# A change to a kernel

A Trainium2 kernel in Tile. Each change is traced through the code before it is run; then its result is given, and at the end why.

## The inputs

From the reference program:

~~~python
D_MODEL = 1024
BATCH = 1
SEQ = 256
DEPTH = 2
PL_DIM = 256
EPS = 1e-6
A_WIDTH = 512
A_GROUPS = 8
CONV_W = 3
SB_HEADS = 8
SB_HEAD_DIM = 64
SB_WIDTH = SB_HEADS * SB_HEAD_DIM
Q_BLOCK = 128
IN_EVEN = 3 * A_WIDTH + 3 * SB_WIDTH
MIX_EVEN = A_WIDTH + SB_WIDTH
C_WIDTH = 2048
C_GROUPS = 8
C_GROUP_DIM = C_WIDTH // C_GROUPS
CHUNK = 128
N_GROUPS = 4
EXP_PER_GROUP = 8
N_EXPERTS = N_GROUPS * EXP_PER_GROUP
TOP_K = 2
D_EXPERT = 256
N_EVEN = (DEPTH + 1) // 2
N_ODD = DEPTH // 2
kernel_name = "hybrid_conv_stickbreak_gmlp_hmoe"
_drawn_inputs = setup_inputs
def setup_inputs(seed: int = 0) -> dict:
    key = jax.random.key(seed)
    ks = jax.random.split(key, 24)
    D = D_MODEL
    return {
        "x": _nrm(ks[0], (BATCH, SEQ, D), 1.0),
        "p": _nrm(ks[1], (DEPTH, BATCH, SEQ, PL_DIM), 1.0),
        "norm_mix": _gain(ks[2], (DEPTH, D)),
        "norm_ffn": _gain(ks[3], (DEPTH, D)),
        "norm_pl": _gain(ks[4], (DEPTH, D)),
        "final_norm": _gain(ks[5], (D,)),
        "w_in_even": _nrm(ks[6], (N_EVEN, D, IN_EVEN), D ** -0.5),
        "conv_w_even": _nrm(ks[7], (N_EVEN, CONV_W, A_WIDTH), CONV_W ** -0.5),
        "w_out_even": _nrm(ks[8], (N_EVEN, MIX_EVEN, D), MIX_EVEN ** -0.5),
        "w_in_odd": _nrm(ks[9], (N_ODD, D, 2 * C_WIDTH), D ** -0.5),
        "g_v_odd": _gain(ks[10], (N_ODD, C_WIDTH)),
        "w_s_odd": _nrm(ks[11], (N_ODD, C_GROUPS, CHUNK, CHUNK), CHUNK ** -0.5),
        "b_s_odd": 1.0 + _nrm(ks[12], (N_ODD, C_GROUPS, CHUNK), 0.02),
        "w_out_odd": _nrm(ks[13], (N_ODD, C_WIDTH, D), C_WIDTH ** -0.5),
        "router_c": _nrm(ks[14], (DEPTH, D, N_GROUPS), D ** -0.5),
        "router_c_b": _nrm(ks[15], (DEPTH, N_GROUPS), 0.01),
        "router_f": _nrm(ks[16], (DEPTH, D, N_EXPERTS), D ** -0.5),
        "router_f_b": _nrm(ks[17], (DEPTH, N_EXPERTS), 0.01),
        "moe_w1": _nrm(ks[18], (DEPTH, N_EXPERTS, D, D_EXPERT), D ** -0.5),
        "moe_w3": _nrm(ks[19], (DEPTH, N_EXPERTS, D, D_EXPERT), D ** -0.5),
        "moe_w2": _nrm(ks[20], (DEPTH, N_EXPERTS, D_EXPERT, D), D_EXPERT ** -0.5),
        "w_pe": _nrm(ks[21], (DEPTH, PL_DIM, D), PL_DIM ** -0.5),
        "w_pg": _nrm(ks[22], (DEPTH, D, D), D ** -0.5),
    }
def setup_inputs(seed=0):
    import zlib
    import numpy as np
    out = dict(_drawn_inputs(seed))
    spreads = {}
    factors = {'norm_pl': 34.405,
     'final_norm': 7.271,
     'g_v_odd': 25.588,
     'b_s_odd': 17.959,
     'router_c_b': 24.66,
     'router_f_b': 3.669}
    for name, (base, spread) in spreads.items():
        noise = np.random.default_rng([zlib.crc32(name.encode()), seed]).standard_normal(out[name].shape)
        drawn = base * np.exp(spread * noise) if base else spread * noise
        out[name] = __import__('jax').numpy.asarray(drawn.astype(out[name].dtype))
    for name, factor in factors.items():
        out[name] = (out[name] * factor).astype(out[name].dtype)
    return out
~~~

## The kernel

This version passes the check below. Parts that the changes do not touch are left out, as marked.

~~~python
from contextlib import ExitStack
import concourse.bass as bass
import concourse.tile as tile
from concourse import mybir
from concourse.bass import ds
F32 = mybir.dt.float32
F32R = mybir.dt.float32r
BF16 = mybir.dt.bfloat16
I32 = mybir.dt.int32
AF = mybir.ActivationFunctionType
ALU = mybir.AluOpType
AX = mybir.AxisListType
P = 128
T = 256
D = 1024
KD = 8
EPS = 1e-6
NG = 4
EPG = 8
NE = 32
# ... lines 21 to 27 stand in the diff
BIG_BUFS = 6
OVER_AT = 20
def body(tc, x, p, norm_mix, norm_ffn, norm_pl, final_norm,
         w_in_even, conv_w_even, w_out_even,
         w_in_odd, g_v_odd, w_s_odd, b_s_odd, w_out_odd,
         router_c, router_c_b, router_f, router_f_b,
         moe_w1, moe_w3, moe_w2, w_pe, w_pg, out, stop=None):
    nc = tc.nc
    ctx = ExitStack()
    cp = ctx.enter_context(tc.tile_pool(name="cp", bufs=1))
    rawp = ctx.enter_context(tc.tile_pool(name="rawp", bufs=RAW_BUFS))
    whp = ctx.enter_context(tc.tile_pool(name="whp", bufs=2))
    bigp = ctx.enter_context(tc.tile_pool(name="bigp", bufs=BIG_BUFS))
    ap_ = ctx.enter_context(tc.tile_pool(name="actp", bufs=2))
    sp_ = ctx.enter_context(tc.tile_pool(name="smallp", bufs=2))
    pp = ctx.enter_context(tc.tile_pool(name="pp", bufs=2, space=bass.MemoryType.PSUM))
    def f(a):
        return a.bitcast(F32)
    def psum(name, tag="mm", dt=F32):
        n = 1024 if tag == "y" else 512
# ... lines 48 to 56 stand in the diff
    def small(name, shape, dt=F32):
        return sp_.tile(shape, dt, name=name, tag=name)
    loads, units = [], []
    pos = {"load": 0, "split": 0, "take": 0}
    raws = {}
    def add_load(srcs, b):
        loads.append((srcs, b))
        return len(loads) - 1
    def add_chunk(src, b, eng="a", parts=1):
        n = 2048 // b
        if parts == 1:
            li = add_load([(src, 0)], b)
        else:
            st = n // parts
            li = add_load([(src[:, i * st:(i + 1) * st, :], i * st) for i in range(parts)], b)
        units.append((b, [(li, slice(i * (n // parts), (i + 1) * (n // parts)),
                           slice(i * (n // parts), (i + 1) * (n // parts)), slice(0, b))
                          for i in range(parts)], eng))
# ... lines 75 to 85 left out
    def emit_split(i):
        b, pieces, eng = units[i]
        emit_loads(max(pc[0] for pc in pieces) + 1)
        wh = whp.tile([P, 2048], F32R, name="wh", tag="wh", bufs=WH_BUFS)
        wl = whp.tile([P, 2048], F32R, name="wl", tag="wl", bufs=WL_BUFS)
        wh = wh.rearrange("p (a b) -> p a b", b=b)
        wl = wl.rearrange("p (a b) -> p a b", b=b)
        for li, rs, ds_, cs in pieces:
            src = raws[li][:, rs, :]
# ... lines 95 to 100 left out
    def take():
        i = pos["take"]
        pos["take"] += 1
        while pos["split"] < min(i + 1 + AHEAD, len(units)):
            emit_split(pos["split"])
            pos["split"] += 1
        last = max(pc[0] for pc in units[i][1])
        emit_loads(last + RAW_BUFS)
        return done.pop(i)
    def col_chunk(w, c0, **kw):
        add_chunk(w[:, c0:c0 + 256].rearrange("(k p) n -> p k n", p=P), 256, **kw)
    def row_chunks(w, c0, **kw):
        v = w[:, c0:c0 + 512].rearrange("(k p) n -> p k n", p=P)
        for k0 in (0, 4):
            add_chunk(v[:, k0:k0 + 4, :], 512, **kw)
    def out_chunk(w, kt, **kw):
        add_chunk(w.rearrange("(k p) n -> p k n", p=P)[:, kt:kt + 2, :], D, **kw)
    def moe_units(li):
        def w13(w, e):
            return add_load([(w[li, e].rearrange("(p k) n -> p k n", k=KD), 0)], DE)
        def half(l1, l3, k0):
            s = slice(k0, k0 + 4)
            units.append((512, [(l1, s, slice(0, 4), slice(0, DE)),
                                (l3, s, slice(0, 4), slice(DE, 2 * DE))], "a"))
        for e in range(NE + 1):
            if e < NE:
                l1 = w13(moe_w1, e)
                l3 = w13(moe_w3, e)
                half(l1, l3, 0)
                half(l1, l3, 4)
# ... lines 131 to 137 stand in the diff
    for i in range(2):
        for c0 in (0, 1024, 512):
            col_chunk(wi, c0 + 256 * i, eng="d")
# ... lines 141 to 149 stand in the diff
    for b in range(4):
        row_chunks(w_in_odd[0], 2048 + 512 * b)
    col_chunk(w_in_odd[0], 0)
    for i in range(8):
        if i < 7:
            col_chunk(w_in_odd[0], 256 * (i + 1), eng="d")
        out_chunk(w_out_odd[0], 2 * i, eng="d")
    layer_units(1)
    def mm3(ps, xh, xl, wh, wl, start, stop):
        nc.tensor.matmul(ps, xh, wh, start=start, stop=False)
# ... lines 160 to 174 stand in the diff
                   allow_small_or_imprecise_dtypes=True)
    ident = cp.tile([P, P], F32, name="ident")
    nc.vector.tensor_scalar(ident, jp, 0.0, None, op0=ALU.is_equal)
    mhalf = cp.tile([P, 2], F32, name="mhalf")
    nc.vector.memset(mhalf, -0.5)
    ident_r = cp.tile([P, P], F32R, name="ident_r")
    nc.vector.tensor_copy(ident_r, ident)
    ident_b = cp.tile([P, P], BF16, name="ident_b")
    nc.vector.tensor_copy(ident_b, ident)
    negmask = cp.tile([P, P], BF16, name="negmask")
    nc.vector.tensor_scalar(negmask, jp, 0.0, NEG, op0=ALU.is_le, op1=ALU.mult)
    negtri = cp.tile([P, P], F32, name="negtri")
    nc.vector.tensor_scalar(negtri, jp, 0.0, -1.0, op0=ALU.is_le, op1=ALU.mult)
    negones = cp.tile([P, P], F32, name="negones")
    nc.vector.memset(negones, -1.0)
    upper_b = cp.tile([P, P], BF16, name="upper_b")
    nc.vector.tensor_scalar(upper_b, jp, 0.0, None, op0=ALU.is_gt)
    ones_b = cp.tile([P, P], BF16, name="ones_b")
    nc.vector.memset(ones_b, 1.0)
    causal = cp.tile([P, P], F32, name="causal")
    nc.vector.tensor_scalar(causal, jp, 0.0, None, op0=ALU.is_ge)
    slots = cp.tile([P, NG, P], F32, name="slots")
    nc.gpsimd.iota(slots, pattern=[[256, NG], [1, P]], base=0, channel_multiplier=0,
                   allow_small_or_imprecise_dtypes=True)
    desc = cp.tile([P, 2, 8], F32, name="desc")
    nc.gpsimd.iota(desc, pattern=[[0, 2], [-1, 8]], base=8, channel_multiplier=0,
                   allow_small_or_imprecise_dtypes=True)
    gbase = cp.tile([P, 2, NG], F32, name="gbase")
    nc.gpsimd.iota(gbase, pattern=[[0, 2], [256, NG]], base=0, channel_multiplier=0,
# ... lines 204 to 215 stand in the diff
        nc.gpsimd.dma_start(wr[:, :, NG:36], router_f[li].rearrange("(p k) n -> p k n", k=KD))
# ... lines 217 to 234 stand in the diff
        def rows(self):
            ps = psum("rb", "mm")
            for tt in range(2):
                nc.tensor.transpose(ps[:, tt * P:(tt + 1) * P],
                                    self.r[:, tt:tt + 1].to_broadcast([P, P]), ident)
            rb = act("rbc", [P, T])
            nc.vector.tensor_copy(rb, ps[:, 0:T])
            return rb
    def rstd_of(a, b):
        r = small("rstd", [P, 2])
        e = small("msq", [P, 2])
# ... lines 246 to 264 stand in the diff
        for c in range(2):
            o = ps[:, c * T:(c + 1) * T]
            s = slice(c * P, (c + 1) * P)
            for k in range(KD):
                nc.tensor.matmul(o, wh[:, k, s], xH[:, k, :], start=(k == 0), stop=False)
                nc.tensor.matmul(o, wh[:, k, s], xL[:, k, :], start=False, stop=False)
                nc.tensor.matmul(o, wl[:, k, s], xH[:, k, :], start=False, stop=(k == KD - 1))
        return ps.rearrange("p (c t) -> p c t", t=T)
    def proj_rows(xH, xL, tag="mm"):
        pss = [psum("pr", tag) for _ in range(2)]
        for i in range(2):
            wh, wl = take()
            for tt in range(2):
                s = slice(tt * P, (tt + 1) * P)
                for k in range(4):
                    kk = 4 * i + k
                    mm3(pss[tt], xH[:, kk, s], xL[:, kk, s], wh[:, k, :], wl[:, k, :],
                        kk == 0, kk == KD - 1)
        return pss
    def out_acc(ps, ys, first, last):
        wh, wl = take()
        for tt in range(2):
            s = slice(tt * P, (tt + 1) * P)
            for n in range(2):
                c = slice(n * 512, (n + 1) * 512)
                for j, (yH, yL) in enumerate(ys):
                    mm3(ps[tt][:, c], yH[:, s], yL[:, s], wh[:, j, c], wl[:, j, c],
                        first and j == 0, last and j == 1)
    def add_h(ps, tt, n):
        c = slice(n * 512, (n + 1) * 512)
        nc.vector.tensor_tensor(h[:, tt, c], h[:, tt, c], ps, op=ALU.add)
    def finish_mixer(ops, norm):
# ... lines 297 to 315 stand in the diff
        nc.vector.scalar_tensor_tensor(qk[:, 0, 0:2, :], ps, 0.125, bt(rb), op0=ALU.mult,
                                       op1=ALU.mult)
        ps = proj_cols(xH, xL)
        nc.vector.scalar_tensor_tensor(qk[:, 0, 2:4, :], ps, 0.125, bt(rb), op0=ALU.mult,
                                       op1=ALU.mult)
        rb2 = act("rbc", [P, T])
        nc.vector.tensor_tensor(rb2, rb, rb, op=ALU.mult)
        for i in range(2):
            ps = proj_cols(xH, xL)
            nc.vector.tensor_tensor(qk[:, 1, 2 * i:2 * i + 2, :], ps, bt(rb), op=ALU.mult)
        vps = proj_rows(xH, xL)
        v = big("v", [P, 2, 512])
        for tt in range(2):
            nc.scalar.activation(v[:, tt], vps[tt], AF.Copy, scale=r[:, tt:tt + 1])
        yH = big("yH", [P, 8, T], F32R)
        yL = big("yL", [P, 8, T], F32R)
        zs, sps, aTs = {}, {}, {}
        def att_z(hp):
            z = pp.tile([P, 2, 512], F32, name="z", tag="y")
            for i in range(2):
                rr = slice(i * 64, (i + 1) * 64)
                kT = qk[rr, 1, hp, :]
                qT = qk[rr, 0, hp, :]
                nc.tensor.matmul(z[:, i, 0:256], kT[:, 0:P], qT, start=True, stop=True)
                nc.tensor.matmul(z[:, i, 256:384], kT[:, P:T], qT[:, P:T], start=False, stop=True,
                                 skip_group_check=True)
                nc.tensor.matmul(z[:, i, 0:128], ident_b, negmask, start=False, stop=True,
                                 skip_group_check=True)
                nc.tensor.matmul(z[:, i, 256:384], ident_b, negmask, start=False, stop=True,
# ... lines 345 to 357 stand in the diff
                nc.tensor.matmul(z[:, i, 0:256], negtri, sp[:, i, 0:256], start=False, stop=True,
                                 skip_group_check=True)
                nc.tensor.matmul(z[:, i, 128:256], negones, sp[:, i, 256:384], start=False,
# ... lines 361 to 369 stand in the diff
            for i in range(2):
                vs = slice(hp * P, (hp + 1) * P)
                nc.tensor.matmul(yb[:, i, :], v[:, 0, vs], aT[:, i, 0:256], start=True, stop=True)
                nc.tensor.matmul(yb[:, i, 128:256], v[:, 1, vs], aT[:, i, 256:384], start=False,
                                 stop=True, skip_group_check=True)
            for i in range(2):
                rr = slice(i * 64, (i + 1) * 64)
                nc.scalar.copy(yH[rr, 4 + hp, :], yb[rr, i, :])
                nc.vector.tensor_tensor(yL[rr, 4 + hp, :], yb[rr, i, :], f(yH[rr, 4 + hp, :]),
                                        op=ALU.subtract)
# ... lines 380 to 382 left out
        for i in range(2):
            def go(s):
                for fn, hp in steps.get(3 * i + s, []):
                    fn(hp)
            go(0)
            hps = proj_cols(xH, xL)
            hs = act("hs", [P, 2, T])
            nc.vector.tensor_tensor(hs, hps, bt(rb2), op=ALU.mult)
            go(1)
            gps = proj_cols(xH, xL)
            zc = act("zc", [P, 2, T + 2])
            nc.vector.memset(zc[:, :, 0:2], 0.0)
            nc.vector.tensor_tensor(zc[:, :, 2:T + 2], gps, hs, op=ALU.mult)
            acc = act("hs", [P, 2, T])
            for c in range(2):
                j = 2 * i + c
                nc.vector.tensor_scalar(acc[:, c], zc[:, c, 0:T], cols[:, j:j + 1], None,
                                        op0=ALU.mult)
                for w in (1, 2):
                    nc.vector.scalar_tensor_tensor(acc[:, c], zc[:, c, w:T + w],
                                                   cols[:, 4 * w + j:4 * w + j + 1], acc[:, c],
                                                   op0=ALU.mult, op1=ALU.add)
            nc.vector.tensor_tensor(acc, acc, bt(rb), op=ALU.mult)
            go(2)
            bps = proj_cols(xH, xL)
            nc.vector.tensor_tensor(acc, bps, acc, op=ALU.mult)
# ... lines 409 to 421 stand in the diff
        ssp = small("ssp", [P, 2, 4])
        for b in range(4):
# ... lines 424 to 429 stand in the diff
                sq = act("junk", [P, 512], BF16)
                nc.vector.scalar_tensor_tensor(sq, v[tt][:, b, :], 1.0 / 2048, v[tt][:, b, :],
                                               op0=ALU.mult, op1=ALU.mult,
                                               accum_out=ssp[:, tt, b:b + 1])
        def proj_u():
            ups = proj_cols(xH, xL)
            u = act("u", [P, 2, T])
            nc.vector.tensor_tensor(u, ups, bt(rb), op=ALU.mult)
            nc.scalar.activation(u, u, AF.Gelu_apprx_tanh)
            return u
        ss = small("ssv", [P, 2, 2])
        nc.vector.tensor_tensor(ss, ssp[:, :, 0:2], ssp[:, :, 2:4], op=ALU.add)
        rv = rstd_of(ss[:, :, 0], ss[:, :, 1])
        wms = big("wms", [P, 2, 8, P])
        for c in range(2):
            nc.vector.tensor_scalar(wms[:, c], w_sT, rv[:, c:c + 1], None, op0=ALU.mult)
        u_next = proj_u()
        ops = [psum("ops", "y") for _ in range(2)]
        for i in range(8):
            u = u_next
            gps = psum("gps", "tp").rearrange("p (j t) -> p j t", t=T)
            for j in range(2):
                dt = 2 * i + j
                for c in range(2):
                    vs = slice((dt % 4) * P, (dt % 4) * P + P)
                    nc.tensor.matmul(gps[:, j, c * P:(c + 1) * P], v[c][:, dt // 4, vs],
                                     wms[:, c, i, :], start=True, stop=True)
            gt = act("gt", [P, 2, T])
            for j in range(2):
                dt = 2 * i + j
                bb = b_bc[:, i, :].unsqueeze(1).to_broadcast([P, 2, P])
                nc.vector.scalar_tensor_tensor(
                    gt[:, j, :].rearrange("p (c t) -> p c t", t=P),
                    gps[:, j, :].rearrange("p (c t) -> p c t", t=P),
                    cols[:, gv_c + dt:gv_c + 1 + dt], bb, op0=ALU.mult, op1=ALU.add)
            nc.vector.tensor_tensor(gt, gt, u, op=ALU.mult)
            yH = act("yH", [P, 2, T], F32R)
            yL = act("yL", [P, 2, T], F32R)
            nc.scalar.copy(yH, gt)
# ... lines 469 to 485 stand in the diff
        lps = psum("lps", "mm")
        lg = small("lg", [P, 2, 36])
        for tt in range(2):
            o = lps[:, tt * 64:tt * 64 + 36]
            for k in range(KD):
                nc.tensor.matmul(o, hT[:, k, tt * P:(tt + 1) * P], wr[:, k, :], start=(k == 0),
                                 stop=(k == KD - 1))
            nc.vector.scalar_tensor_tensor(lg[:, tt], o, r[:, tt:tt + 1], br, op0=ALU.mult,
                                           op1=ALU.add)
        def bc(a, n):
            return a.unsqueeze(2).to_broadcast([P, 2, n])
        def first_max(vals, n, tagp, extra=None):
# ... lines 498 to 501 left out
            nc.vector.tensor_tensor(eq, eq, desc[:, :, 0:n], op=ALU.mult)
# ... lines 503 to 521 left out
        nc.vector.tensor_tensor(rsel, rps[:, 0:8].rearrange("p (a b) -> p a b", b=NG), G,
                                op=ALU.mult)
        key = small("key", [P, 2])
        nc.vector.tensor_reduce(key, rsel, axis=AX.X, op=ALU.add)
        Ss, state = {}, {}
        xgH = big("xgH", [P, 2, KD, P], F32R)
        xgL = big("xgL", [P, 2, KD, P], F32R)
        def select(gi):
            S = act("S", [P, 2, P])
            for tt in range(2):
                nc.vector.tensor_scalar(S[:, tt], slots[:, gi, :], key[:, tt:tt + 1], None,
                                        op0=ALU.is_equal)
            Ss[gi] = S
        def gather(S, k0, dh, dl, dfull=None):
# ... lines 536 to 577 stand in the diff
        zc = small("zcs", [P, 2])
        nc.vector.tensor_reduce(zc, ec, axis=AX.X, op=ALU.add)
        pr = small("pr", [P, 2, NG, EPG])
        nc.vector.tensor_tensor(pr, lg[:, :, NG:36].rearrange("p a (g e) -> p a g e", e=EPG),
                                G.unsqueeze(3).to_broadcast([P, 2, NG, EPG]), op=ALU.mult)
        lsel = small("lsel", [P, 2, EPG])
        nc.vector.tensor_reduce(lsel, pr.rearrange("p a g e -> p a e g"), axis=AX.X, op=ALU.add)
        m1, E1 = first_max(lsel, EPG, "f1")
        l2 = small("l2", [P, 2, EPG])
        nc.vector.scalar_tensor_tensor(l2, E1, NEG, lsel, op0=ALU.mult, op1=ALU.add)
        m2, E2 = first_max(l2, EPG, "f2")
        nc.vector.tensor_tensor(E1, E1, E2, op=ALU.add)
        nc.vector.tensor_tensor(lsel, lsel, bc(m1, EPG), op=ALU.subtract)
        nc.scalar.activation(lsel, lsel, AF.Exp)
        nc.vector.tensor_tensor(lsel, lsel, E1, op=ALU.mult)
        zf = small("zf", [P, 2])
        nc.vector.tensor_reduce(zf, lsel, axis=AX.X, op=ALU.add)
        nc.vector.tensor_tensor(zf, zf, zc, op=ALU.mult)
# ... lines 596 to 614 left out
        def slot_rows(S, gi, name):
            n = EPG if gi is not None else NE
            c0 = EPG * gi if gi is not None else 0
            ps = psum("sl", "tp")
# ... lines 619 to 624 left out
            gt = small(name, [P, n + 1])
            nc.vector.tensor_copy(gt, ps[:, 0:n + 1])
            st = act("ST", [P, T], F32R)
            nc.scalar.copy(st, ps[:, 128:128 + T])
            return gt, st
        def scatter(st, oH, oL, tt, n):
            s = slice(tt * P, (tt + 1) * P)
            c = slice(n * 512, (n + 1) * 512)
            ps = psum("sc", "tp")
            nc.tensor.matmul(ps, st[:, s], oH[:, c], start=True, stop=False)
            nc.tensor.matmul(ps, st[:, s], oL[:, c], start=False, stop=True)
            add_h(ps, tt, n)
        state[0] = slot_rows(Ss[0], 0, "gts")
        hps, ys = {}, {}
        def up(e, half):
# ... lines 640 to 642 left out
            wh, wl = take()
# ... lines 644 to 647 left out
        def hidden(e):
            gts = state[e // EPG][0]
            sl = act("sl", [P, DE])
            nc.scalar.activation(sl, hps[e][:, 0:DE], AF.Silu, scale=gts[:, EPG:EPG + 1])
            he = act("he", [P, DE])
# ... lines 653 to 655 left out
        def turn_hidden(he):
            tp = psum("htp", "tp")
            for j in range(2):
                nc.tensor.transpose(tp[:, j * P:(j + 1) * P], he[:, j::2], ident)
            gH = act("gH", [P, 2, P], F32R)
            gL = act("gL", [P, 2, P], F32R)
            tv = tp[:, 0:256].rearrange("p (j t) -> p j t", t=P)
# ... lines 663 to 665 left out
        def down(e, gH, gL):
# ... lines 667 to 669 left out
            wh, wl = take()
# ... lines 671 to 682 left out
        extra = []
        def pop():
            if extra:
                extra.pop(0)()
        def queue_in(gi):
# ... lines 688 to 692 left out
            extra.extend([a, lambda: gather_group(gi, 4), c])
        def queue_out(gi, o):
            st = state[gi][1]
            for n in range(2):
                for tt in range(2):
                    extra.append(lambda tt=tt, n=n: scatter(st, o[:, 0], o[:, 1], tt, n))
        def overflow():
            cnt = nc.values_load(cmi[0:1, 0:1], min_val=0, max_val=T)
            with tc.If(cnt > P):
                S = act("Sov", [P, 2, P])
                for tt in range(2):
                    nc.vector.tensor_scalar(S[:, tt], slots[:, 0, :], kov[:, tt:tt + 1], None,
                                            op0=ALU.is_equal)
                xg = big("xgo", [P, KD, P])
                gather(S, 0, None, None, xg)
                gather(S, 4, None, None, xg)
                gts, st = slot_rows(S, None, "gtso")
                yo = big("yo", [P, D])
                nc.vector.memset(yo, 0.0)
                with tc.For_i(0, NE, 1) as ei:
                    wt = {}
                    for nm, w, k in (("w1", moe_w1, KD), ("w3", moe_w3, KD), ("w2", moe_w2, 2)):
                        t = rawp.tile([P, 2048], F32, name=nm + "o", tag="raw")
                        wt[nm] = t.rearrange("p (a b) -> p a b", a=k)
                        nc.sync.dma_start(wt[nm], w[li, ds(ei, 1)].rearrange(
                            "o (p k) n -> p (o k) n", k=k))
                    hp = psum("hps", "mm")
                    for i, nm in enumerate(("w1", "w3")):
                        for k in range(KD):
                            nc.tensor.matmul(hp[:, i * DE:(i + 1) * DE], xg[:, k, :],
                                             wt[nm][:, k, :], start=(k == 0), stop=(k == KD - 1))
                    sl = act("sl", [P, DE])
                    nc.scalar.activation(sl, hp[:, 0:DE], AF.Silu, scale=gts[:, NE:NE + 1])
                    he = act("he", [P, DE])
                    nc.vector.scalar_tensor_tensor(he, sl, gts[:, ds(ei, 1)], hp[:, DE:2 * DE],
                                                   op0=ALU.mult, op1=ALU.mult)
                    tp = psum("htp", "tp")
                    for j in range(2):
                        nc.tensor.transpose(tp[:, j * P:(j + 1) * P], he[:, j::2], ident)
                    gT = act("gTo", [P, 2, P])
                    nc.vector.tensor_copy(gT, tp[:, 0:256].rearrange("p (j t) -> p j t", t=P))
                    for n in range(2):
                        c = slice(n * 512, (n + 1) * 512)
                        yp = psum("yop", "tp")
                        for j in range(2):
                            nc.tensor.matmul(yp, gT[:, j, :], wt["w2"][:, j, c], start=(j == 0),
                                             stop=(j == 1))
                        nc.vector.tensor_tensor(yo[:, c], yo[:, c], yp, op=ALU.add)
                o = big("o", [P, 2, D], F32R)
                nc.scalar.copy(o[:, 0], yo)
                nc.vector.tensor_tensor(o[:, 1], yo, f(o[:, 0]), op=ALU.subtract)
# ... lines 744 to 750 stand in the diff
                if e % EPG == EPG - 3 and e // EPG < NG - 1:
                    queue_in(e // EPG + 1)
                if e == OVER_AT:
                    overflow()
                up(e, 0)
                if prev is not None:
                    gHL = turn_hidden(prev[1])
                pop()
                up(e, 1)
                he = hidden(e)
                pop()
            else:
                gHL = turn_hidden(prev[1])
            if prev is not None:
                down(prev[0], *gHL)
                if prev[0] % EPG == EPG - 1:
# ... lines 767 to 786 stand in the diff
            for tt in range(2):
                gt = act("gt", [P, 512])
# ... lines 789 to 796 stand in the diff
        nc.gpsimd.dma_start(t, p[li, 0].rearrange("(a t) d -> t a d", t=P))
        return t
    def dump():
# ... lines 800 to 811 stand in the diff
    w_raw = big("w_raw", [P, 8, P])
# ... lines 813 to 851 stand in the diff
        'router_c_b', 'router_f', 'router_f_b', 'moe_w1', 'moe_w3', 'moe_w2', 'w_pe', 'w_pg']
def kernel(**inputs):
    import numpy as np
    import concourse.bacc as bacc
# ... lines 856 to 858 left out
    for name in _INS:
        a = np.ascontiguousarray(inputs[name])
        arrays[f"in_{name}_dram"] = a
        args.append(nc.dram_tensor(f"in_{name}_dram", a.shape, mybir.dt.from_np(a.dtype),
                                   kind="ExternalInput").ap())
    args.append(nc.dram_tensor("out_0_dram", (1, T, D), F32, kind="ExternalOutput").ap())
# ... lines 865 to 868 left out
~~~

## The check

Each version is built for the chip and then run in the instruction-level simulator with its race detector on. The run must end, and the outputs must be finite and agree with the reference within bounds. A version can fail by a data race, a semaphore race, a deadlock, NaN or inf, wrong values, a read of memory that it has not written, or a refusal by the build. The simulator fills memory that was never written with NaN and refuses most reads of bytes that still belong to an earlier tile. Tile gives a tile its slot at its first write; tiles of one tag take their slots in the order in which the code first writes them, while other ready work may be reordered; a deadlock over slots is found when the kernel is built.

## Change 1, to the kernel above

~~~diff
--- before.py
+++ after.py
@@ -21,7 +21,8 @@
 DE = 256
 HEADS = 8
 NEG = -1.0e30
-RAW_BUFS = 8
+RAW_BUFS = 7
+GROW_BUFS = 2
 WH_BUFS = 3
 WL_BUFS = 2
 AHEAD = 1
@@ -48,9 +49,9 @@
         return pp.tile([P, n], dt, name=name, tag=tag)
     def big(name, shape, dt=F32):
         return bigp.tile(shape, dt, name=name, tag="big")
-    act_tag = {"na": "wa", "u": "wa", "sl": "wa", "ptok": "wa",
-               "sp": "wb", "gt": "wb", "he": "wb", "pH": "wb",
-               "aT": "wc", "hs": "wc", "yH": "wc", "gH": "wc", "pL": "wc", "gTo": "wc",
+    act_tag = {"att": "wa", "u": "wa", "sl": "wa", "ptok": "wa",
+               "gt": "wb", "he": "wb",
+               "hs": "wc", "yH": "wc", "gH": "wc", "gTo": "wc",
                "zc": "wd", "yL": "wd", "gL": "wd", "vsq": "wd", "Sov": "wd"}
     def act(name, shape, dt=F32):
         return ap_.tile(shape, dt, name=name, tag=act_tag.get(name, name))
@@ -131,7 +132,7 @@
             if e > 0:
                 add_chunk(moe_w2[li, e - 1].rearrange("(p j) n -> p j n", j=2), D)
     wi, wo = w_in_even[0], w_out_even[0]
-    col_chunk(wi, 1536, parts=2)
+    col_chunk(wi, 1536, parts=2, eng="d")
     for c0 in (1792, 2048, 2304):
         col_chunk(wi, c0)
     row_chunks(wi, 2560)
@@ -141,9 +142,14 @@
     EVEN_ORDER = [4, 6, 0, 2]
     for kt in EVEN_ORDER:
         out_chunk(wo, kt, eng="d")
+    def pe_unit(li, n):
+        src = w_pe[li].rearrange("(p j) n -> p j n", j=2)[:, :, n * 512:(n + 1) * 512]
+        l = add_load([(src, 0)], 512)
+        units.append((512, [(l, slice(0, 2), slice(0, 2), slice(0, 512))], "a"))
     def layer_units(li):
-        add_chunk(w_pe[li].rearrange("(p j) n -> p j n", j=2), D)
+        pe_unit(li, 0)
         moe_units(li)
+        pe_unit(li, 1)
         for c0 in (0, 512):
             row_chunks(w_pg[li], c0)
     layer_units(0)
@@ -160,15 +166,16 @@
         nc.tensor.matmul(ps, xl, wh, start=False, stop=False)
         nc.tensor.matmul(ps, xh, wl, start=False, stop=stop)
     h = cp.tile([P, 2, D], F32, name="h")
-    for tt in range(2):
-        nc.sync.dma_start(h[:, tt], x[0, tt * P:(tt + 1) * P, :])
-    rows = cp.tile([60, P], F32, name="rows")
-    nc.scalar.dma_start(rows[28:36, :], norm_mix[0].rearrange("(k c) -> k c", c=P))
+    def gain(row, eng=None):
+        g = cp.tile([P, D], F32, name="grow", tag="grow", bufs=GROW_BUFS)
+        (eng or nc.gpsimd).dma_start(g, row.to_broadcast([P, D]))
+        return g
+    nc.sync.dma_start(h[:, 0], x[0, 0:P, :])
+    g_mix0 = gain(norm_mix[0:1, :], nc.sync)
+    nc.sync.dma_start(h[:, 1], x[0, P:T, :])
+    rows = cp.tile([28, P], F32, name="rows")
     nc.scalar.dma_start(rows[0:12, :], conv_w_even[0].rearrange("i (j c) -> (i j) c", c=P))
     nc.scalar.dma_start(rows[12:28, :], g_v_odd[0].rearrange("(j c) -> j c", c=P))
-    nc.scalar.dma_start(rows[36:44, :], norm_pl[0].rearrange("(k c) -> k c", c=P))
-    nc.scalar.dma_start(rows[44:52, :], norm_mix[1].rearrange("(k c) -> k c", c=P))
-    nc.scalar.dma_start(rows[52:60, :], norm_pl[1].rearrange("(k c) -> k c", c=P))
     emit_loads(RAW_BUFS)
     jp = cp.tile([P, P], F32, name="jp")
     nc.gpsimd.iota(jp, pattern=[[1, P]], base=0, channel_multiplier=-1,
@@ -204,12 +211,12 @@
                    allow_small_or_imprecise_dtypes=True)
     gbase_b = cp.tile([P, 2, NG], BF16, name="gbase_b")
     nc.vector.tensor_copy(gbase_b, gbase)
-    cols = cp.tile([P, 60], F32, name="cols")
-    tpc = psum("tpc", "tp")
-    nc.tensor.transpose(tpc[:, 0:60], rows, ident[0:60, 0:60])
-    nc.vector.tensor_copy(cols, tpc[:, 0:60])
-    conv_c, gv_c = 0, 12
-    gain_c = {"mix0": 28, "pl0": 36, "mix1": 44, "pl1": 52}
+    cols = cp.tile([P, 28], F32, name="cols")
+    gv_c = 12
+    def make_cols():
+        tpc = psum("tpc", "tp")
+        nc.tensor.transpose(tpc[:, 0:28], rows, ident[0:28, 0:28])
+        nc.vector.tensor_copy(cols, tpc[:, 0:28])
     def router_operands(li):
         wr = cp.tile([P, KD, 36], F32, name=f"wr{li}", tag="wr", bufs=2)
         nc.gpsimd.dma_start(wr[:, :, 0:NG], router_c[li].rearrange("(p k) n -> p k n", k=KD))
@@ -217,18 +224,24 @@
         br = cp.tile([P, 36], F32, name=f"br{li}", tag="br", bufs=2)
         nc.gpsimd.dma_start(br[:, 0:NG], router_c_b[li:li + 1, :].to_broadcast([P, NG]))
         nc.gpsimd.dma_start(br[:, NG:36], router_f_b[li:li + 1, :].to_broadcast([P, NE]))
-        gf = cp.tile([P, KD], F32, name=f"gf{li}", tag="gf", bufs=2)
-        nc.gpsimd.dma_start(gf, norm_ffn[li].rearrange("(p k) -> p k", k=KD))
-        nc.vector.tensor_tensor(wr, wr, gf.unsqueeze(2).to_broadcast([P, KD, 36]), op=ALU.mult)
-        return wr, br, gf
+        return wr, br
     class Norm:
-        def __init__(self):
+        def __init__(self, g):
             self.ss = small("ss", [P, 2, 2])
+            self.g = g
+            self.hg = big("hg", [P, 2, D])
             self.r = None
-        def square(self, tt, n):
+        def quarter(self, tt, n, eng="a"):
+            c = slice(n * 512, (n + 1) * 512)
+            nc.vector.tensor_tensor(self.hg[:, tt, c], h[:, tt, c], self.g[:, c], op=ALU.mult)
             junk = act("junk", [P, 512], BF16)
-            nc.scalar.activation(junk, h[:, tt, n * 512:(n + 1) * 512], AF.Square,
-                                 scale=1.0 / 32.0, accum_out=self.ss[:, tt, n:n + 1])
+            if eng == "a":
+                nc.scalar.activation(junk, h[:, tt, c], AF.Square, scale=1.0 / 32.0,
+                                     accum_out=self.ss[:, tt, n:n + 1])
+            else:
+                nc.vector.scalar_tensor_tensor(junk, h[:, tt, c], 1.0 / D, h[:, tt, c],
+                                               op0=ALU.mult, op1=ALU.mult,
+                                               accum_out=self.ss[:, tt, n:n + 1])
         def rstd(self):
             self.r = rstd_of(self.ss[:, :, 0], self.ss[:, :, 1])
             return self.r
@@ -246,19 +259,16 @@
         nc.vector.scalar_tensor_tensor(e, a, EPS, b, op0=ALU.add, op1=ALU.add)
         nc.gpsimd.tensor_tensor(r, e, mhalf, op=ALU.pow)
         return r
-    def turn(tt, n, g0, hi, lo):
+    def turn(norm, tt, n, hi, lo):
         tp = psum("tp", "tp")
         for j in range(4):
             k = 4 * n + j
-            nc.tensor.transpose(tp[:, j * P:(j + 1) * P], h[:, tt, k * P:(k + 1) * P], ident)
-        for j in range(4):
-            k = 4 * n + j
-            g = cols[:, g0 + k:g0 + k + 1]
-            o = tp[:, j * P:(j + 1) * P]
-            dh = hi[:, k, tt * P:(tt + 1) * P]
-            nc.scalar.activation(dh, o, AF.Copy, scale=g)
-            nc.vector.scalar_tensor_tensor(lo[:, k, tt * P:(tt + 1) * P], o, g, f(dh),
-                                           op0=ALU.mult, op1=ALU.subtract)
+            nc.tensor.transpose(tp[:, j * P:(j + 1) * P], norm.hg[:, tt, k * P:(k + 1) * P], ident)
+        tv = tp.rearrange("p (k t) -> p k t", t=P)
+        dh = hi[:, 4 * n:4 * n + 4, tt * P:(tt + 1) * P]
+        nc.scalar.copy(dh, tv)
+        nc.vector.tensor_tensor(lo[:, 4 * n:4 * n + 4, tt * P:(tt + 1) * P], tv, f(dh),
+                                op=ALU.subtract)
     def proj_cols(xH, xL):
         wh, wl = take()
         ps = psum("pc")
@@ -297,19 +307,18 @@
         for tt in range(2):
             for n in range(2):
                 add_h(ops[tt][:, n * 512:(n + 1) * 512], tt, n)
-                norm.square(tt, n)
+                norm.quarter(tt, n)
     def bt(a):
         return a.unsqueeze(1).to_broadcast([P, 2, T])
-    def even_mixer(norm):
+    def even_mixer(norm, g_next, ptok):
         xH = big("xTH", [P, KD, T], F32R)
         xL = big("xTL", [P, KD, T], F32R)
         for tt in range(2):
             for n in range(2):
-                turn(tt, n, gain_c["mix0"], xH, xL)
-        for tt in range(2):
-            for n in range(2):
-                norm.square(tt, n)
+                norm.quarter(tt, n)
+                turn(norm, tt, n, xH, xL)
         r = norm.rstd()
+        make_cols()
         qk = big("qk", [P, 2, 4, T])
         ps = proj_cols(xH, xL)
         rb = norm.rows()
@@ -345,13 +354,12 @@
                                  skip_group_check=True)
             zs[hp] = z
             zv = z[:, :, 0:384]
-            na = act("na", [P, 2, 384])
+            na = act("att", [P, 2, 384])
             nc.scalar.activation(na, zv, AF.Abs)
             nc.scalar.activation(na, na, AF.Exp, scale=-1.0)
             nc.scalar.activation(na, na, AF.Ln, bias=1.0)
-            sp = act("sp", [P, 2, 384])
-            nc.vector.scalar_tensor_tensor(sp, zv, 0.0, na, op0=ALU.max, op1=ALU.add)
-            sps[hp] = sp
+            nc.vector.scalar_tensor_tensor(na, zv, 0.0, na, op0=ALU.max, op1=ALU.add)
+            sps[hp] = na
         def att_sum(hp):
             z, sp = zs[hp], sps[hp]
             for i in range(2):
@@ -361,9 +369,8 @@
                                  stop=True, skip_group_check=True)
                 nc.tensor.matmul(z[:, i, 256:384], negtri, sp[:, i, 256:384], start=False,
                                  stop=True, skip_group_check=True)
-            aT = act("aT", [P, 2, 384])
-            nc.scalar.activation(aT, z[:, :, 0:384], AF.Exp)
-            aTs[hp] = aT
+            nc.scalar.activation(sp, z[:, :, 0:384], AF.Exp)
+            aTs[hp] = sp
         def att_av(hp):
             aT = aTs[hp]
             yb = psum("yb", "tp").rearrange("p (i t) -> p i t", t=T)
@@ -409,13 +416,14 @@
             nc.scalar.copy(yH[:, 2 * i:2 * i + 2, :], acc)
             nc.vector.tensor_tensor(yL[:, 2 * i:2 * i + 2, :], acc, f(yH[:, 2 * i:2 * i + 2, :]),
                                     op=ALU.subtract)
+        pT = turn_p(ptok)
         ops = [psum("ops", "y") for _ in range(2)]
         for i, kt in enumerate(EVEN_ORDER):
             out_acc(ops, [(yH[:, kt + j, :], yL[:, kt + j, :]) for j in range(2)], i == 0, i == 3)
-        nxt = Norm()
+        nxt = Norm(g_next)
         finish_mixer(ops, nxt)
-        return nxt
-    def odd_mixer(norm, xH, xL, w_sT, b_bc):
+        return nxt, pT
+    def odd_mixer(norm, xH, xL, w_sT, b_bc, make_w_sT, g_next, ptok):
         r = norm.rstd()
         rb = None
         v = [big("v0", [P, 4, 512]), big("v1", [P, 4, 512])]
@@ -424,6 +432,8 @@
             pss = proj_rows(xH, xL)
             if b == 0:
                 rb = norm.rows()
+            if b == 2:
+                make_w_sT()
             for tt in range(2):
                 nc.scalar.activation(v[tt][:, b, :], pss[tt], AF.Gelu_apprx_tanh,
                                      scale=r[:, tt:tt + 1])
@@ -469,17 +479,41 @@
             nc.vector.tensor_tensor(yL, gt, f(yH), op=ALU.subtract)
             if i < 7:
                 u_next = proj_u()
+            else:
+                pT = turn_p(ptok)
             out_acc(ops, [(yH[:, j, :], yL[:, j, :]) for j in range(2)], i == 0, i == 7)
-        nxt = Norm()
+        nxt = Norm(g_next)
         finish_mixer(ops, nxt)
-        return nxt
-    def moe(li, norm, wr, br, gf, ptok):
+        return nxt, pT
+    def turn_p(ptok):
+        pH = cp.tile([P, 2, T], F32R, name="pH", tag="pH")
+        pL = cp.tile([P, 2, T], F32R, name="pL", tag="pL")
+        for tt in range(2):
+            tp = psum("tp", "tp")
+            for k in range(2):
+                nc.tensor.transpose(tp[:, k * P:(k + 1) * P], ptok[:, tt, k::2], ident)
+            tv = tp[:, 0:256].rearrange("p (k t) -> p k t", t=P)
+            dh = pH[:, :, tt * P:(tt + 1) * P]
+            nc.scalar.copy(dh, tv)
+            nc.vector.tensor_tensor(pL[:, :, tt * P:(tt + 1) * P], tv, f(dh), op=ALU.subtract)
+        return pH, pL
+    def embed(pT, pe, n):
+        pH, pL = pT
+        wh, wl = take()
+        for tt in range(2):
+            s = slice(tt * P, (tt + 1) * P)
+            ps = psum("peps", "mm")
+            for j in range(2):
+                mm3(ps, pH[:, j, s], pL[:, j, s], wh[:, j, :], wl[:, j, :], j == 0, j == 1)
+            nc.scalar.copy(pe[:, tt, n * 512:(n + 1) * 512], ps)
+    def moe(li, norm, wr, br, pT, g_next):
+        hg = norm.hg
         hT = big("hT", [P, KD, T])
         for tt in range(2):
             for k0 in (0, 4):
                 tp = psum("tp", "tp")
                 for k in range(4):
-                    nc.tensor.transpose(tp[:, k * P:(k + 1) * P], h[:, tt, k0 + k::KD], ident)
+                    nc.tensor.transpose(tp[:, k * P:(k + 1) * P], hg[:, tt, k0 + k::KD], ident)
                 nc.scalar.copy(hT[:, k0:k0 + 4, tt * P:(tt + 1) * P],
                                tp.rearrange("p (k t) -> p k t", t=P))
         r = norm.rstd()
@@ -536,42 +570,22 @@
             ps = psum("gat", "tp")
             for k in range(4):
                 for tt in range(2):
-                    nc.tensor.matmul(ps[:, k * P:(k + 1) * P], h[:, tt, k0 + k::KD], S[:, tt],
+                    nc.tensor.matmul(ps[:, k * P:(k + 1) * P], hg[:, tt, k0 + k::KD], S[:, tt],
                                      start=(tt == 0), stop=(tt == 1))
-            for k in range(4):
-                o = ps[:, k * P:(k + 1) * P]
-                g = gf[:, k0 + k:k0 + k + 1]
-                if dfull is not None:
-                    nc.scalar.activation(dfull[:, k0 + k, :], o, AF.Copy, scale=g)
-                else:
-                    nc.scalar.activation(dh[:, k0 + k, :], o, AF.Copy, scale=g)
-                    nc.vector.scalar_tensor_tensor(dl[:, k0 + k, :], o, g, f(dh[:, k0 + k, :]),
-                                                   op0=ALU.mult, op1=ALU.subtract)
+            pv = ps.rearrange("p (k t) -> p k t", t=P)
+            if dfull is not None:
+                nc.scalar.copy(dfull[:, k0:k0 + 4, :], pv)
+            else:
+                nc.scalar.copy(dh[:, k0:k0 + 4, :], pv)
+                nc.vector.tensor_tensor(dl[:, k0:k0 + 4, :], pv, f(dh[:, k0:k0 + 4, :]),
+                                        op=ALU.subtract)
         def gather_group(gi, k0):
             gather(Ss[gi], k0, xgH[:, gi % 2], xgL[:, gi % 2])
         select(0)
         gather_group(0, 0)
         gather_group(0, 4)
-        pH = act("pH", [P, 2, T], F32R)
-        pL = act("pL", [P, 2, T], F32R)
-        for tt in range(2):
-            tp = psum("tp", "tp")
-            for k in range(2):
-                nc.tensor.transpose(tp[:, k * P:(k + 1) * P], ptok[:, tt, k::2], ident)
-            tv = tp[:, 0:256].rearrange("p (k t) -> p k t", t=P)
-            dh = pH[:, :, tt * P:(tt + 1) * P]
-            nc.scalar.copy(dh, tv)
-            nc.vector.tensor_tensor(pL[:, :, tt * P:(tt + 1) * P], tv, f(dh), op=ALU.subtract)
-        wh, wl = take()
         pe = big("pe", [P, 2, D])
-        for tt in range(2):
-            s = slice(tt * P, (tt + 1) * P)
-            for n in range(2):
-                c = slice(n * 512, (n + 1) * 512)
-                ps = psum("peps", "mm")
-                for j in range(2):
-                    mm3(ps, pH[:, j, s], pL[:, j, s], wh[:, j, c], wl[:, j, c], j == 0, j == 1)
-                nc.scalar.copy(pe[:, tt, c], ps)
+        embed(pT, pe, 0)
         ec = small("ec", [P, 2, NG])
         nc.vector.tensor_tensor(ec, lc, bc(mc, NG), op=ALU.subtract)
         nc.scalar.activation(ec, ec, AF.Exp)
@@ -744,7 +758,6 @@
                 for tt in range(2):
                     for n in range(2):
                         scatter(st, o[:, 0], o[:, 1], tt, n)
-        nxt = Norm()
         prev = None
         for e in range(NE + 1):
             if e < NE:
@@ -767,20 +780,21 @@
                     queue_out(prev[0] // EPG, group_out(prev[0] // EPG))
             pop()
             prev = (e, he) if e < NE else None
-        while extra:
-            pop()
+        nxt = Norm(g_next())
         for n in range(2):
             for tt in range(2):
-                nxt.square(tt, n)
+                pop()
+                nxt.quarter(tt, n)
         return pe, nxt
-    def per_layer(name, norm, pe, after):
+    def per_layer(norm, pT, pe, g_next, after=None):
         xH = big("xTH", [P, KD, T], F32R)
         xL = big("xTL", [P, KD, T], F32R)
         for n in range(2):
             for tt in range(2):
-                turn(tt, n, gain_c[name], xH, xL)
+                turn(norm, tt, n, xH, xL)
         r = norm.rstd()
-        nxt = Norm()
+        embed(pT, pe, 1)
+        nxt = Norm(g_next)
         for n in range(2):
             c = slice(n * 512, (n + 1) * 512)
             pss = proj_rows(xH, xL)
@@ -789,8 +803,9 @@
                 nc.scalar.activation(gt, pss[tt], AF.Sigmoid, scale=r[:, tt:tt + 1])
                 nc.vector.tensor_tensor(gt, gt, pe[:, tt, c], op=ALU.mult)
                 nc.vector.tensor_tensor(h[:, tt, c], h[:, tt, c], gt, op=ALU.add)
-                nxt.square(tt, n)
-                after(tt, n)
+                nxt.quarter(tt, n)
+                if after is not None:
+                    after(nxt, tt, n)
         return nxt
     def load_p(li):
         t = act("ptok", [P, 2, 256])
@@ -800,12 +815,23 @@
         for tt in range(2):
             nc.scalar.dma_start(out[0, tt * P:(tt + 1) * P, :], h[:, tt])
         ctx.close()
-    norm = even_mixer(Norm())
+    r0 = router_operands(0)
+    p0 = load_p(0)
+    g_ffn0 = gain(norm_ffn[0:1, :])
+    norm, pT = even_mixer(Norm(g_mix0), g_ffn0, p0)
     if stop == "m0":
         return dump()
-    r0 = router_operands(0)
-    pe, norm = moe(0, norm, *r0, load_p(0))
+    pe, norm = moe(0, norm, *r0, pT, lambda: gain(norm_pl[0:1, :]))
     if stop == "moe0":
+        return dump()
+    xT = {}
+    def turn_next(nxt, tt, n):
+        if not xT:
+            xT["h"] = big("xTH1", [P, KD, T], F32R)
+            xT["l"] = big("xTL1", [P, KD, T], F32R)
+        turn(nxt, tt, n, xT["h"], xT["l"])
+    norm = per_layer(norm, pT, pe, gain(norm_mix[1:2, :]), turn_next)
+    if stop == "pl0":
         return dump()
     wsb = big("wsb", [P, 2, 8, P])
     w_sT, b_bc = wsb[:, 0], wsb[:, 1]
@@ -813,39 +839,28 @@
     nc.gpsimd.dma_start(w_raw, w_s_odd[0].rearrange("g t s -> t g s"))
     nc.gpsimd.dma_start(b_bc.rearrange("p g t -> p (g t)"),
                         b_s_odd.rearrange("o g t -> o (g t)").to_broadcast([P, 1024]))
-    xT = {}
-    def turn_next(tt, n):
-        if not xT:
-            xT["h"] = big("xTH1", [P, KD, T], F32R)
-            xT["l"] = big("xTL1", [P, KD, T], F32R)
-        turn(tt, n, gain_c["mix1"], xT["h"], xT["l"])
-    norm = per_layer("pl0", norm, pe, turn_next)
-    if stop == "pl0":
-        return dump()
-    for g0 in (0, 4):
-        tp = psum("wtp", "tp")
-        for k in range(4):
-            nc.tensor.transpose(tp[:, k * P:(k + 1) * P], w_raw[:, g0 + k, :], ident)
-        nc.vector.tensor_tensor(w_sT[:, g0:g0 + 4, :], tp.rearrange("p (k t) -> p k t", t=P),
-                                causal.unsqueeze(1).to_broadcast([P, 4, P]), op=ALU.mult)
     r1 = router_operands(1)
-    norm = odd_mixer(norm, xT["h"], xT["l"], w_sT, b_bc)
+    p1 = load_p(1)
+    def make_w_sT():
+        for g0 in (0, 4):
+            tp = psum("wtp", "tp")
+            for k in range(4):
+                nc.tensor.transpose(tp[:, k * P:(k + 1) * P], w_raw[:, g0 + k, :], ident)
+            nc.vector.tensor_tensor(w_sT[:, g0:g0 + 4, :], tp.rearrange("p (k t) -> p k t", t=P),
+                                    causal.unsqueeze(1).to_broadcast([P, 4, P]), op=ALU.mult)
+    norm, pT = odd_mixer(norm, xT["h"], xT["l"], w_sT, b_bc, make_w_sT,
+                         gain(norm_ffn[1:2, :]), p1)
     if stop == "m1":
         return dump()
-    pe, norm = moe(1, norm, *r1, load_p(1))
+    pe, norm = moe(1, norm, *r1, pT, lambda: gain(norm_pl[1:2, :]))
     if stop == "moe1":
         return dump()
-    g_fin = big("g_fin", [P, D])
-    nc.gpsimd.dma_start(g_fin, final_norm.unsqueeze(0).to_broadcast([P, D]))
-    hg = big("hg", [P, 2, D])
-    def scale_out(tt, n):
-        c = slice(n * 512, (n + 1) * 512)
-        nc.vector.tensor_tensor(hg[:, tt, c], h[:, tt, c], g_fin[:, c], op=ALU.mult)
-    norm = per_layer("pl1", norm, pe, scale_out)
+    norm = per_layer(norm, pT, pe, gain(final_norm.unsqueeze(0)))
     r = norm.rstd()
     for tt in range(2):
-        nc.vector.tensor_scalar(hg[:, tt], hg[:, tt], r[:, tt:tt + 1], None, op0=ALU.mult)
-        nc.sync.dma_start(out[0, tt * P:(tt + 1) * P, :], hg[:, tt])
+        nc.vector.tensor_scalar(norm.hg[:, tt], norm.hg[:, tt], r[:, tt:tt + 1], None,
+                                op0=ALU.mult)
+        nc.sync.dma_start(out[0, tt * P:(tt + 1) * P, :], norm.hg[:, tt])
     ctx.close()
 _INS = ['x', 'p', 'norm_mix', 'norm_ffn', 'norm_pl', 'final_norm', 'w_in_even', 'conv_w_even',
         'w_out_even', 'w_in_odd', 'g_v_odd', 'w_s_odd', 'b_s_odd', 'w_out_odd', 'router_c',
~~~

### Trace

1. Hunks in order.
 - Constants: `RAW_BUFS` 8→7; new `GROW_BUFS = 2`.
 - `act_tag`: `att` replaces `na` in "wa"; `sp`, `aT`, `pH`, `pL` leave "wb" and "wc".
 - Units: first chunk goes to `eng="d"`; `w_pe` is split into `pe_unit(li, 0)` before the experts and `pe_unit(li, 1)` after them.
 - Prologue: `gain` rows (tag "grow"); `rows` shrinks from 60 to 28, `cols` likewise, with `make_cols` later.
 - `router_operands`: `gf` removed.
 - `Norm`: holds `hg` (tag "big"); `quarter` replaces `square`; `turn` transposes `hg`.
 - Even mixer: attention works in place in one tile; `turn_p` is called there and in the odd mixer.
 - `moe`: router, gather and overflow read `hg`; `embed` halves; four pops at the end.
 - `per_layer`, top level: new order of `wsb`, `w_raw`, `load_p`, and output through `norm.hg`.

2. SBUF space, in bytes per partition. Raw: 2048·4 = 8192 less. Grow: 2·1024·4 = 8192 more. `pH` and `pL` in `cp`: 2·2·256·4 = 4096 more. Tag "wb" drops from 2·384·4 = 3072 to 2048, twice: 2048 less; "wc" the same. `cols` loses 128 and `gf` 64. The sum is 192 bytes less, so space cannot be what refuses it.

3. Do the gains arrive whole and in time? `row.to_broadcast([P, D])` fills all of `g`. Order over two slots: mix0, ffn0, pl0, mix1, ffn1, pl1, final. pl0 needs mix0 free; its last reader is the even mixer's first quarters. mix1 needs ffn0, last read in `finish_mixer`. ffn1 needs pl0, last read at the end of `moe(0)`. Every releaser stands earlier in the code. The GpSimd queue, which the Trainium skill calls strict FIFO, therefore never holds a `pow` behind a DMA that needs that `pow`.

4. Are `rows` and `cols` complete? DMAs write rows 0:12 and 12:28, and the transpose uses `ident[0:28, 0:28]`. Reads: `cols[:, 4 * w + j]`, at most 11, and `gv_c + dt`, 12 to 27. `make_cols` precedes both. No unwritten column is read.

5. Does `w_pe` match the takes? Order for a layer: pe half 0, experts, pe half 1, four `w_pg` chunks. Takes: `embed(pT, pe, 0)`, `up`/`down`, `embed(pT, pe, 1)`, `proj_rows` twice at two units each. They agree. The pe unit fills rows 0 and 1 of `wh` and `wl`, and `embed` reads `wh[:, j, :]` for j = 0, 1 only. Row p·2+j pairs with `ptok[:, tt, k::2]`. The body of `emit_loads` is left out. `pe` columns 0:512 come in `moe` and 512:1024 in `per_layer`, before the gate multiply.

6. Does "wa" with two slots stall? `p0` takes one slot before the even mixer and keeps it until `turn_p`; only one slot remains for the four `att` tiles. `steps` is left out, so suppose z(1) is written before sum(0). `Abs` of head pair 1 waits for att(0) to be freed by `att_av(0)`. That needs sum(0), an Exp in place, and a "tp" bank; none needs another "wa" tile or att(1). Tile may run that ready work first, so no cycle. In the odd layer `p1` also holds one slot; `u(i)` is last read in `nc.vector.tensor_tensor(gt, gt, u, op=ALU.mult)`, ahead of the next `proj_u()`. `turn_p` at i = 7 frees `ptok` before the next `sl`.

7. Is the in-place attention sound? The softplus writes `na` while reading it elementwise at the same index. The sum matmuls read `sp`, then Exp overwrites it; that write-after-read is tracked by Tile. The Exp reads only `z`, which the sum has finished.

8. "big" has six slots. Even mixer: `hg`, `xTH`, `xTL`, `qk`, `v`, `yH` fill six; `yL` is seventh and takes `hg`'s, free after the turns since `rows` reads only `r`. `per_layer` at n = 0: old `hg` is free after the turns, leaving `pe`, `xTH`, `xTL`, new `hg`, `xTH1`, `xTL1`: exactly six. Odd: `xTH1`, `xTL1`, `w_raw`, `wsb`, `v0`, `v1`: six; `wms` takes `w_raw`'s, whose last reader is `make_w_sT` at b = 2, printed before `wms`. Each seventh has a releaser that does not depend on it.

9. Overflow at e = 20 is the tight place. Live: `hg` (group 3 is gathered only at e = 21), `xgH`, `xgL`, `pe`; then `xgo` and `yo` make six. Group 1's `o` came at e = 16 and its four scatters pop by e = 17. Then `o = big("o", ...)` is a seventh. `xgo` is last read by the matmuls in the `For_i`, which ends before `nc.scalar.copy(o[:, 0], yo)`, so its slot can return inside the `If`. The "tp" tag already needs such returns there: `gat`, `gat`, `sl` over two slots, and the scatters after the loop. No reader of `xgo` waits on `o`.

10. Does `RAW_BUFS = 7` starve the overflow's three raw tiles? After the take of w2[18], loads reach `last + RAW_BUFS`: six are ahead in seven slots, one free. Splitting the second half of expert 20 frees w1[20] and w3[20], giving three. With eight it was seven ahead and one free, so the margin does not move. That split fits `wh` (3) and `wl` (2) once `down(18)` is done.

11. Are scatters left undone at the end? `while extra` is gone. `queue_out(3)` in the e = 32 trip adds four; that trip's last `pop()` takes one, the four new pops take the other three. Queue order is (n, tt) with n outer, the same as the quarters, so each h piece is updated before `quarter` reads it.

12. Values. `turn`, router and gather now see h·g before the transpose, replacing g after it; `wr` is correspondingly no longer scaled, so gain enters once. `hg[:, tt, k0 + k::KD]` gives channel 8p+k, matching the `(p k)` weights. `hg` is taken before scatters alter `h`, so the gathered rows stay h·g of the unaltered `h`. Squares still use `h`. The final `norm.hg` holds h·final_norm and is scaled by `r` before its DMA.

13. `pH` has one buffer: layer 0's last read is `embed(pT, pe, 1)` in `per_layer`, and the rewrite comes in the odd mixer. PSUM still uses "mm", "tp" and "y" with unchanged sizes. New VectorE operations take at most one PSUM input, and the GpSimd ones touch none.

14. Nothing followed led to a failure. The riskiest new access is the overflow's `o` as a seventh "big" tile, closed by `xgo`'s last read in the loop before it; a slot deadlock there is the residual possibility. The forecast is a pass.

Verdict before the run: it passes the check (chance of passing: 77 in 100).

### Result

The version deadlocked.

~~~text
DeadlockException: Deadlock detected!
Tile grow_4143 (needed by I-4144, InstDMACopy from kernel.py::171) is waiting for a slot of tag 'grow' (without tag= or offset=, a tile's tag is its name) of pool 'cp' (bufs=2); all of that tag's slots are held by grow_3861, grow_3889.
Tile wl_2962 (needed by I-2964, InstTensorTensor from kernel.py::100) is waiting for a slot of tag 'wl' (without tag= or offset=, a tile's tag is its name) of pool 'whp' (bufs=2); all of that tag's slots are held by wl_2789, wl_2933.
Tile wh_2981 (needed by I-2983, InstTensorCopy from kernel.py::97) is waiting for a slot of tag 'wh' (without tag= or offset=, a tile's tag is its name) of pool 'whp' (bufs=3); all of that tag's slots are held by wh_2788, wh_2932, wh_2961.
Tile xgo_2826 (needed by I-2822, BassTileConditionalBlock from kernel.py::715) is waiting for a slot of tag 'big' of pool 'bigp' (bufs=6); only 4 of that tag's slots are held (by hg_1111, pe_1227, xgH_1200, xgL_1201), but this control-flow block can't start until as many are free as its body uses.
If the tiles on a line above must be live at the same time, raise bufs= for their tag or give some of them another tag.
  line 880, in kernel: with tile.TileContext(nc) as tc:
~~~

## Trying a fix

The last line of the message names the root: the conditional block of `overflow()` cannot start. `hg`, `pe`, `xgH` and `xgL` hold four of six "big" slots, leaving two, while its body writes three such tiles: `xgo`, `yo` and `o`. Step 9 relied on `xgo` returning inside the block, which does not help the block to start: by this message as many slots must be free first as its body uses. The change set it off by making `gather` read `hg`, so `self.hg = big("hg", [P, 2, D])` stays live past e = 20; before, three tiles were held. The lines for `grow`, `wl` and `wh` name tiles first written after the block, with likely waits behind it. The body must need two slots. `xgo` and `yo` take 4096 bytes each of an 8192-byte slot, so one tile holds both; a later `OVER_AT` would not help, because the block reads `hg` itself.

~~~diff
--- before.py
+++ after.py
@@ -718,9 +718,10 @@
                     nc.vector.tensor_scalar(S[:, tt], slots[:, 0, :], kov[:, tt:tt + 1], None,
                                             op0=ALU.is_equal)
-                xg = big("xgo", [P, KD, P])
+                xy = big("xgo", [P, 2, KD, P])
+                xg = xy[:, 0]
                 gather(S, 0, None, None, xg)
                 gather(S, 4, None, None, xg)
                 gts, st = slot_rows(S, None, "gtso")
-                yo = big("yo", [P, D])
+                yo = xy[:, 1].rearrange("p k t -> p (k t)")
                 nc.vector.memset(yo, 0.0)
                 with tc.For_i(0, NE, 1) as ei:
~~~

The body now writes two "big" tiles, the shared one and `o`, and two slots are free, in both layers. The shared tile is 8192 bytes, the existing slot size, so no space is added. Its halves are disjoint and use the same view idiom as `wsb`. The raw count also holds: four of seven remain after the second split of expert 20, leaving the three the body needs. The risk is a later slot fault hidden so far; a pass is likelier. Chance of passing: 83 in 100.

The patched version passed the check.

The run confirms that two "big" tiles in the body, the shared one and `o`, fit the two free slots; it was not run on a chip. The patch cures the shortage and gives up none of the change, but leaves no spare slot at the block. The forecast's "four of seven remain" rests on the left-out body of `emit_loads`, so it is likely at best; the pass shows only that the raw slots sufficed. The two new views were tested together, not singly. The line that names the root is the last of the four tile lines, not the last line of the message. That the body "must need two slots" was too strong: the message also offers a higher `bufs` or another tag, and neither was tried.

## Why change 1 failed

The rule comes from the message: a conditional block starts only when as many slots of a tag are free as its body uses. How uses are counted is not printed, but two free were too few for three `big(...)` tiles and enough for two.

Before the change `gather` read `h` from pool `cp`, so only `pe`, `xgH` and `xgL` were held. The three slots then free protected the same body.

On a chip. The build stops while the instructions are being ordered, so no program exists and nothing reaches a chip.

The trace in hindsight. Step 9 went wrong. It counted the four held tiles and the three of the body correctly, then closed with "so its slot can return inside the `If`". That treated the block like straight-line code. The comparison with "tp" settles nothing: that tag has two slots in all, and nothing printed shows the block starting with fewer than both of them free, whereas four of the six "big" slots stay held by tiles from outside the block.

The rule that everything in an `If` is scheduled as one discrete unit should have left the seventh tile open. Counting 6 - 4 = 2 against three `big(...)` calls, beside 6 - 3 = 3 before the change, showed the lost margin. Step 14 ranked this place as the riskiest, but repeated the unsupported closing.

The patched version passed with the same four tiles held and one body tile fewer, which bears the count out.

To carry over. When a change keeps one more tile of a shared tag live across a `tc.If`, compare the slots left free at its start with all tiles of that tag its body writes, up to the tag's `bufs` (this body writes more than two "tp" tiles over two slots, and versions with it passed), and while some slots are held from outside do not count on one body tile taking another's slot.
